# A change to a kernel

A Trainium2 kernel in Tile. Each change is traced through the code before it is run; then its result is given, and at the end why.

## The inputs

From the reference program:

~~~python
D_MODEL = 1024
BATCH = 1
SEQ = 256
DEPTH = 2
GRID_W = 64
CTX_LEN = 256
N_MIXERS = 2
N_EVEN = (DEPTH + 1) // 2
N_ODD = DEPTH // 2
CHUNK = 128
A_WIDTH = D_MODEL
A_GROUPS = 16
A_GROUP_CH = A_WIDTH // A_GROUPS
HEAD_DIM = 64
N_Q_HEADS = D_MODEL // HEAD_DIM
N_KV_HEADS = 4
Q_PER_KV = N_Q_HEADS // N_KV_HEADS
QKV_WIDTH = (N_Q_HEADS + 2 * N_KV_HEADS) * HEAD_DIM
WINDOW = 128
BLOCK = 128
ROPE_BASE = 10000.0
D_FF = (7 * D_MODEL) // 2
N_EXPERTS = 8
TOP_K = 2
EPS = 1e-6
NEG_INF = -1e30
kernel_name = 'hybrid_chunkmlp_swa_moe_dit'
_first_inputs = setup_inputs
_narrow_inputs = setup_inputs
~~~

The reference program's inputs, by name, type and shape:

~~~text
x: float32 [1, 256, 1024]
c: float32 [1, 1024]
ctx: float32 [1, 256, 1024]
c_ctx: float32 [1024]
ada_w: float32 [2, 1024, 6144]
ada_b: float32 [2, 6144]
norm_g: float32 [2, 2, 1024]
final_g: float32 [1024]
a_w_in: float32 [1, 1024, 2048]
a_v_g: float32 [1, 1024]
a_v_b: float32 [1, 1024]
a_w_s: float32 [1, 16, 128, 128]
a_b_s: float32 [1, 16, 128]
a_w_out: float32 [1, 1024, 1024]
b_w_qkv: float32 [1, 1024, 1536]
b_sink: float32 [1, 16]
b_w_out: float32 [1, 1024, 1024]
ffn_w_gate: float32 [1, 1024, 3584]
ffn_w_up: float32 [1, 1024, 3584]
ffn_w_down: float32 [1, 3584, 1024]
moe_w_router: float32 [1, 1024, 8]
moe_w_gate: float32 [1, 8, 1024, 3584]
moe_w_up: float32 [1, 8, 1024, 3584]
moe_w_down: float32 [1, 8, 3584, 1024]
~~~

## The kernel

This version passes the check below. Parts that the changes do not touch are left out, as marked.

~~~python
import numpy as np
import concourse.bass as bass
import concourse.tile as tile
from concourse import mybir
import concourse._compat as _compat
def _quiet(msg, *args, **kwargs):
    pass
_compat.warn_once_per_call_stack = _quiet
_compat.log.warn_once_per_call_stack = _quiet
F32 = mybir.dt.float32
F32R = mybir.dt.float32r
I32 = mybir.dt.int32
AF = mybir.ActivationFunctionType
OP = mybir.AluOpType
AX = mybir.AxisListType
PSUM = bass.MemoryType.PSUM
P = 128
D = 1024
DT = D // P
# ... lines 20 to 23 left out
DFF = 3584
FT = DFF // P
NE = 8
EPS = 1e-6
NEG = -1e30
GROUPS = 16
UNIT = 2048
# ... lines 31 to 34 left out
Q1S = 2
Q1H = 6
HK = 1, 2
HO = 0, 1
KM = 4
FEED = {(0, 'u', 0): 0, (1, 'g', 0): 2, (1, 'u', 0): 2, (5, 'g', 0): 2, (5, 'u', 0): 2}
# ... lines 41 to 59 stand in the diff
ADAF = (0, (5,)), (1, range(6))
ADA0 = 1, (4,)
ADA = 2
ADB = 1
SIDE = 10, 54, 2
FIRST = 3
NFIRST = 4
BEGIN = "v a a n00 w0 s1 c t3 t2 m00 s1 a q3 a q2 W1 f n10 a n01 n11 b m10 a a n21 m01 s1 s1 a n20 n30 n31 a m11 a s1 m21 n41 a n40 m31 a w1 n51 m20 m30 s1 s1 n50 a m40 a n60 s1 s1 a n61 m41 m51 a m50 m60 m61 n70 n71 m71 m70"
START = {mybir.EngineType.PE, mybir.EngineType.SP}
# ... lines 69 to 76 stand in the diff
    parts = []
    off = 0
    def add(name, a):
        nonlocal off
        a = np.asarray(a, np.float32).reshape(P, -1)
        CST[name] = (off, off + a.shape[1])
        off += a.shape[1]
        parts.append(a)
    add("ident", np.eye(P))
    add("before", i[:, None] < i[None, :])
    add("ones", np.ones((P, P)))
# ... lines 88 to 93 stand in the diff
    add("mask1", np.where(i[None, :] >= i[:, None], 0.0, NEG))
    half = 16
    inv = (np.float32(10000.0) ** (-np.arange(half, dtype=np.float32) / np.float32(half))).astype(np.float32)
    cos = np.zeros((256, 64), np.float32)
    sin = np.zeros((256, 64), np.float32)
    for a, pos in ((0, np.arange(256) // 64), (1, np.arange(256) % 64)):
# ... lines 100 to 107 left out
    return np.ascontiguousarray(np.concatenate(parts, axis=1))
CONST = constants()
def body(tc, nc, I, out, dbg=None):
# ... lines 111 to 113 left out
    V, A, PE = nc.vector, nc.scalar, nc.tensor
    from contextlib import ExitStack
    top = ExitStack()
    with top:
        con = top.enter_context(pool(name="con", bufs=1))
        psp = top.enter_context(pool(name="psum", bufs=1, space=PSUM))
        wst = top.enter_context(pool(name="wst", bufs=3))
        hpool = tc.tile_pool(name="hpool", bufs=1, side="right")
        hp = hpool.__enter__()
        cur = {}
        S2 = 10
        def s2t(dt=F32):
            return ph.tile([P, 512], dt, name="s2", bufs=S2)
        def wtile():
            return ph.tile([P, UNIT], F32R, name="w", bufs=4)
        def wpair():
            return [wtile() for _ in range(2)]
        def mm_ps(dt=F32):
            return psp.tile([P, 512], dt, name="mm", bufs=6)
        def tp_ps(dt=F32):
            return psp.tile([P, 512], dt, name="tp", bufs=2)
        def split(hi, lo, src):
            A.copy(hi, src)
            V.tensor_sub(lo, src, hi)
        def load_unit(src, shape):
            return fill(wst.tile([P, UNIT], F32, name="wst", bufs=3), src, shape)
        def view(t, shape):
            return t[:, :shape[0] * shape[1]].rearrange("p (a b) -> p a b", b=shape[1])
        def fill(t, src, shape):
            v = view(t, shape)
            cur["dma"] = nc.sync.dma_start(v, src).ins
            return v
        def weights(src, shape, load, pair, pieces):
            v = load(src, shape)
            hi, lo = (view(t, shape) for t in pair())
# ... lines 149 to 167 left out
        class Stream:
            def __init__(self, units, load=load_unit, pair=wpair, pieces=4):
                self.units = list(units)
                self.how = load, pair
                self.pieces = pieces
                self.ready = []
# ... lines 174 to 176 left out
            def ahead(self, n):
                while self.units and len(self.ready) < n:
                    self.prepare(self.how[1])
            def take(self, look=1):
                self.ahead(1)
                r = self.ready.pop(0)
                self.ahead(look)
                return r
        def by_rows(W, r0, k, c0, n):
            return W[r0:r0 + k * P, c0:c0 + n].rearrange("(k p) n -> p k n", p=P), (k, n)
        def mm3(ps, sh, sl, mh, ml, start, stop):
            PE.matmul(ps, sh, mh, start=start, stop=False)
            PE.matmul(ps, sh, ml, start=False, stop=False)
            cur["pe"] = PE.matmul(ps, sl, mh, start=False, stop=stop).ins
        ph = top.enter_context(pool(name="all", bufs=1))
        b16 = pool(name="dense", bufs=1, reuse_waits="tile")
# ... lines 193 to 197 left out
        def side_slot(dt, pattern, **kw):
            return ph.tile([P, 4096], dt, name="side", bufs=1).rearrange(pattern, **kw)
# ... lines 200 to 230 left out
        def C(name):
            a, b = CST[name]
            return cst[:, a:b] if b <= SHORT else cst2[:, a - SHORT:b - SHORT]
        ident = C("ident")
# ... lines 235 to 238 left out
        hc = ph.tile([P, DT, 256], F32, name="hc", bufs=1)
# ... lines 240 to 250 left out
        begin.enter_context(tc.manual_schedule(engines=START))
# ... lines 252 to 288 left out
        r0 = con.tile([P, 3, 4], F32, name="r0")
        half = con.tile([P, 4], F32, name="half")
        V.memset(half, -0.5)
        def rpow(out_, in_):
            nc.gpsimd.tensor_tensor(out_, in_, half[:, :in_.shape[-1]], op=OP.pow)
        def squares(c):
            A.activation(vv[:, c, :], xtok[c], AF.Square, accum_out=r0[:, 0, c:c + 1])
        def first_scale(i):
            cs_ = slice(2 * i, 2 * i + 2)
# ... lines 298 to 312 left out
        identr = con.tile([P, P], F32R, name="identr")
        V.tensor_copy(identr, ident)
        modT = [con.tile([P, 48, 2], F32, name=f"modT{l}") for l in range(2)]
        G = [[con.tile([P, DT, 2], F32, name=f"G{l}{n}") for n in range(2)] for l in range(2)]
        g2row = con.tile([P, D], F32, name="g2row")
# ... lines 318 to 325 left out
                t = wst.tile([P, UNIT], F32, name="wst")
# ... lines 327 to 372 left out
        def ada_sum(l, pairs):
            todo = []
            waiting = {}
            def total(ps, w, acc_):
                for s in range(2):
                    j = 32 * (2 * w + s)
                    PE.matmul(ps[j:j + 32, :], ones[:, :32], acc_[s], start=True, stop=True)
# ... lines 380 to 400 left out
            for pair in pairs:
                for w in range(2):
# ... lines 403 to 415 left out
                    def sums(pair=pair, w=w, acc_=acc_):
                        if w == 0:
                            waiting[pair] = mm_ps()
                        total(waiting[pair], w, acc_)
                        if w == 1:
                            todo.append((n + ADB, lambda: finish(waiting.pop(pair), 8 * pair)))
# ... lines 422 to 432 left out
        def mod(l, i, d, s):
            return modT[l][:, 8 * i + d, s:s + 1]
# ... lines 435 to 482 left out
        def project(hi, lo, evict, nfeed=0, look=1):
# ... lines 484 to 497 left out
        def project_heads(hi, lo, toks, evict, after_k=None):
# ... lines 499 to 544 left out
        first = ada_first()
# ... lines 546 to 586 left out
        vgv = wst.tile([P, UNIT], F32, name="wst")
# ... lines 588 to 677 left out
            def __init__(self, l, n):
                self.l, self.n = l, n
                self.r = {}
# ... lines 681 to 695 left out
        def ffn_down(a, hooks):
            u = []
            for run in (((0,), (1,)) if hooks else ((0, 1),)):
                sl = slice(HS[run[0]].start, HS[run[-1]].stop)
                for d in range(DT):
# ... lines 701 to 704 left out
                    with behind("dg"):
                        wh, wl = u[d // 4]
# ... lines 707 to 719 left out
        for g in range(7):
            a = slot(F32R, "p (i f t) -> p i f t", i=2, f=4)
            sg = {}
            def gate_up_mm(ps, u, f, k, sl):
                fs = slice(f * P, f * P + P)
# ... lines 725 to 773 left out
        def rope(ps, c, nh):
            w = nh * 64
            t1 = s2t()
            t2 = s2t()
# ... lines 778 to 820 left out
        def scores(b, g):
# ... lines 822 to 828 left out
            p_ = pp[b][2 * g:2 * g + 2]
# ... lines 830 to 840 left out
            hs = slice(4 * kvh + 2 * g, 4 * kvh + 2 * g + 2)
            V.scalar_tensor_tensor(mx[:, 2, :], mx[:, 0, :], 0.125, nsink[:, hs], op0=OP.mult, op1=OP.min)
            V.tensor_add(mx[:, 3, :], sinkb[:, hs], mx[:, 2, :])
            for i in range(2):
                A.activation(p_[i], sc[i], AF.Exp, bias=mx[:, 2, i:i + 1], scale=0.125,
                             accum_out=mx[:, 4, i:i + 1])
# ... lines 847 to 902 left out
        oT = side_slot(F32R, "p (i d t) -> p i d t", i=2, d=DT)
        pp = {}
        ops = {"P": query_products, "E": query_evict, "S": scores, "T": transposed, "V": values}
        for o, *arg in ATTEND.split():
            ops[o](*map(int, arg))
# ... lines 908 to 941 stand in the diff
        def stages():
            i = len(loaded)
            for n in FIRSTS[FIRSTS.index("side1") + 1:]:
                i += 1
                yield n
            while True:
                for n in RAW + ("yh",) + FIRSTS:
                    if n != "wx" and (n not in ("yh", "side1") or i < YHU):
# ... lines 950 to 962 stand in the diff
                if n in early:
                    return in_halves(fill(early[n], src, shape))
                p = {"wst": wst, "wst3": cur.get("wst3")}[n]
                return in_halves(fill(p.tile([P, UNIT], F32, name=n, bufs=BUFS[n]), src, shape))
# ... lines 967 to 1005 stand in the diff
        ws = s2t()[:, :DT * NE].rearrange("p (k e) -> p k e", k=DT)
        V.tensor_mul(ws, wr, modT[1][:, 24:32, 0:1].to_broadcast([P, DT, NE]))
        V.tensor_mul(wrg, wr, G[1][1][:, :, 0:1].to_broadcast([P, DT, NE]))
        V.tensor_reduce(wrb[:, 0, :], ws.rearrange("p k e -> p e k"), axis=AX.X, op=OP.add)
        pb = mm_ps()
# ... lines 1011 to 1013 left out
        acct = {(c, h): s2t() for c in range(2) for h in range(2)}
        def acc(c, h):
            return sums[:, c, 512 * h:512 * h + 512]
# ... lines 1017 to 1039 left out
        extra = pool(name="wst3", bufs=1, side="right", reuse_waits="tile")
        cur["wst3"] = extra.__enter__()
        lg = con.tile([P, 2, NE], F32, name="lg")
        side = ph.tile([P, 4096], F32, name="side", bufs=1)
        early["side0"], early["side1"] = side[:, :UNIT], side[:, UNIT:]
        sums = early["side1"].rearrange("p (c d) -> p c d", c=2)
# ... lines 1046 to 1068 stand in the diff
        ta = s2t()[:, :4 * NE * NE].rearrange("p (c a b) -> p c a b", c=2, a=NE)
        route = ExitStack()
        route.enter_context(tc.manual_schedule(engines=ROUTE))
        for c in range(2):
            V.scalar_tensor_tensor(lg[:, c, :], lgp[:, NE * c:NE * c + NE], rt[:, c:c + 1], wrb[:, 1, :],
                                   op0=OP.mult, op1=OP.add)
        before, tied = ta[:, :, :, NE:], ta[:, :, :, :NE]
        V.tensor_tensor(tied, other, mine, op=OP.is_equal)
        V.tensor_tensor(before, other, mine, op=OP.is_gt)
        V.tensor_mul(tied, tied, low)
        V.tensor_reduce(rank, ta, axis=AX.X, op=OP.add)
        V.tensor_scalar(sel, rank, 1.5, None, op0=OP.is_lt)
        V.scalar_tensor_tensor(selr, rank, 1.5, rt.unsqueeze(2).to_broadcast([P, 2, NE]), op0=OP.is_lt, op1=OP.mult)
        g2ps = [mm_ps() for _ in range(2)]
        with tc.issue_after(cur["pe"]):
            for m in range(2):
                cur["pe"] = PE.matmul(g2ps[m], ones, gains[m], start=True, stop=True).ins
            for m in range(2):
                A.copy(g2row[:, 512 * m:512 * m + 512], g2ps[m])
        keep_warm(WARM[0])
        pp_ = mm_ps()
        PE.matmul(pp_[:, 0:16], C("before"), sel.rearrange("p c e -> p (c e)"), start=True, stop=False)
        cur["pe"] = PE.matmul(pp_[:, 8:16], ones, sel[:, 0, :], start=False, stop=True).ins
# ... lines 1092 to 1097 stand in the diff
            for c in range(2):
                A.activation(gates[:, c, :], lg[:, c, :], AF.Exp, bias=rs[:, c, 0:1], scale=1.0)
            yield
            V.tensor_mul(gates, gates, sel)
            V.tensor_reduce(rs[:, :, 1], gates, axis=AX.X, op=OP.add)
            V.reciprocal(rs[:, :, 2], rs[:, :, 1])
            V.tensor_mul(gates, gates, rs[:, :, 2:3].to_broadcast([P, 2, NE]))
            pc = tp_ps()
# ... lines 1106 to 1139 stand in the diff
                tmp = s2t()[:, :n * P]
                ps = mm_ps() if first and d0 % 4 else tp_ps()
                for a in range(n):
                    for c in range(2):
                        h, d = divmod(d0 + a, 4)
                        PE.matmul(ps[:, a * P:(a + 1) * P], acct[c, h][:, d * P:(d + 1) * P], oh[:, c, :],
                                  start=(c == 0), stop=(c == 1))
                yield
                for a in range(n):
                    dst, src, g, b = tmp[:, a * P:(a + 1) * P], ps[:, a * P:(a + 1) * P], G[1][1][:, d0 + a, 0:1], mod(1, 3, d0 + a, 0)
                    if first and a:
                        V.tensor_scalar(dst, src, g, b, op0=OP.mult, op1=OP.add)
                    else:
                        A.activation(dst, src, AF.Identity, bias=b, scale=g)
                tmp = tmp.rearrange("p (d s) -> p d s", s=P)
                A.copy(xg[:, 0, d0:d0 + n, :], tmp)
                held.append((d0, tmp))
                if not first or d0:
                    low(xg, *held.pop(0))
                yield
            if first:
                low(xg, *held.pop(0))
                moe_stream.ahead(NHALF)
# ... lines 1163 to 1193 stand in the diff
        def unit():
            while extras:
                try:
                    next(extras[0])
                    break
# ... lines 1199 to 1255 stand in the diff
                yield
                yield
                pb = tp_ps()
                PE.matmul(pb, ones, dg, start=True, stop=True)
                yield
                V.tensor_copy(dst[:, 512 * m:512 * m + 512], pb)
        def output_tiles():
            t = ph.tile([P, UNIT], F32, name="w", bufs=4)
            RB["fg"], RB["junk"] = t[:, :D], t[:, D:]
            pt = tp_ps()
            PE.transpose(pt[:, 0:DT], fgrow, ident[0:DT, 0:DT])
            yield
            fgT = con.tile([P, DT], F32, name="fgT")
            V.tensor_copy(fgT, pt[:, 0:DT])
# ... lines 1270 to 1400 stand in the diff
        "a_w_out", "b_w_qkv", "b_sink", "b_w_out", "ffn_w_gate", "ffn_w_up", "ffn_w_down", "moe_w_router", "moe_w_gate",
        "moe_w_up", "moe_w_down"]
# ... lines 1403 to 1409 stand in the diff
         for n in _INS + ["consts"]}
    out = nc.dram_tensor("out_0_dram", (1, 256, D), F32, kind="ExternalOutput").ap()
    with tile.TileContext(nc) as tc:
        body(tc, nc, I, out)
    r = _run(nc, [arrays], core_ids=[0])
    return r.results[0]["out_0_dram"]
~~~

## The check

Each version is built for the chip and then run in the instruction-level simulator with its race detector on. The run must end, and the outputs must be finite and agree with the reference within bounds. A version can fail by a data race, a semaphore race, a deadlock, NaN or inf, wrong values, a read of memory that it has not written, or a refusal by the build. The simulator fills memory that was never written with NaN and refuses most reads of bytes that still belong to an earlier tile. Tile gives a tile its slot at its first write; tiles of one tag take their slots in the order in which the code first writes them, while other ready work may be reordered; a deadlock over slots is found when the kernel is built.

## Change 1, to the kernel above

~~~diff
--- before.py
+++ after.py
@@ -41,19 +41,16 @@
 KS = 2
 KH = 4
 TK = 1, 2
-HALVES = ((0, 512), (512, 512))
-LAST = ((0, 512), (512, 256), (768, 256))
 ROUTE = {mybir.EngineType.DVE, mybir.EngineType.Activation}
 MOE = {mybir.EngineType.DVE, mybir.EngineType.Activation, mybir.EngineType.PE}
 LOOK = 2
 NHALF = 5
-LHEND = 8, 2
 HB = 5
 FIRSTS = ('wst',) * 3 + ('xgb0', 'side0', 'wx', 'wst3', 'hx', 'side1', 'xgb1')
 FILLS = 'wst wst hx0 wst xgb0 side0 wx wst3 hx1 side1'
 LH = 5
-RAW = ('wst5', 'hc', 'wst2', 'wst4')
-ORDER = ('xgb0', 'xgb1', 'wst5', 'hc', 'wst2', 'wst4', 'yh')
+RAW = ('wsx', 'wst5', 'hc', 'wst2', 'wst4')
+ORDER = ('wsx', 'xgb0', 'xgb1', 'wst5', 'hc', 'wst2', 'wst4', 'yh')
 PLACE = ('xgb', 'wst2', 'wst4', 'wst5', 'sg', 'at', 'yh')
 TACT = 0, 2
 ATTEND = "P0 P1 E0 E1 S00 S01 P2 S10 E2 S11 P3 E3 S20 T03 T01 S21 T00 T02 T11 S30 T12 T13 T10 S31 S40 V0 T23 S41 T21 T20 T22 V1 T32 S50 S51 T30 T33 V2 T31 T41 S60 S61 T42 V3 T40 T43 S70 S71 T52 T53 T51 T50 V4 T60 T62 V5 T70 T61 T73 T63 T72 T71 V6 V7"
@@ -69,8 +66,12 @@
 WARM = 4, 4
 YHU = 40
 GY = 2
-GB = 2
 TMM = (3,)
+MODES = "LLSLLSLS"
+SMALL = 64
+SLOTCAP = [P if m == "L" else SMALL for m in MODES]
+SLOTRANK = [-1] + [MODES[:s].count("S") if m == "S" else MODES.count("S") + MODES[1:s].count("L")
+                   for s, m in enumerate(MODES) if s]
 CST = {}
 def constants():
     i = np.arange(P)
@@ -88,6 +89,8 @@
     add("iota", np.broadcast_to(i[None, :], (P, P)))
     global SHORT
     e = np.arange(NE)
+    add("slotrank", np.broadcast_to(np.array(SLOTRANK)[None, :], (P, NE)))
+    add("slotcap", np.broadcast_to(np.array(SLOTCAP)[None, :], (P, NE)))
     add("lower", np.broadcast_to((e[None, :] < e[:, None]).reshape(1, -1), (P, NE * NE)))
     SHORT = off
     add("mask0", np.where(i[None, :] <= i[:, None], 0.0, NEG))
@@ -908,34 +911,59 @@
         b16.__exit__(None, None, None)
         moe = pool(name="moe", bufs=1, reuse_waits="tile")
         mp = moe.__enter__()
-        NCH = DFF // 512
-        Mg, Mu, Md = I["moe_w_gate"][0], I["moe_w_up"][0], I["moe_w_down"][0]
-        def expert_units():
-            for i in range(NE * NCH):
-                e, j = divmod(i, NCH)
-                last = i == NE * NCH - 1
-                n = 4 if last else 1
-                gate, up = ([by_rows(W[e], 512 * kh, 4, 512 * j, 512) for kh in range(2)] for W in (Mg, Mu))
-                e, j = divmod(i - 1, NCH)
-                down = [by_rows(Md[e], 512 * j + 256 * f2, 2, 0, D) for f2 in range(2)] if i else []
-                for u in gate + up + down:
-                    yield *u, n
-            for c0, n in LAST:
-                yield *by_rows(Md[NE - 1], DFF - 512, 4, c0, n), 4
-        SIZES = {"xgb": 2 * UNIT, "sg": UNIT // 2, "at": UNIT // 2}
+        CH = (1024, 1024, 1024, 512)
+        ids = {}
+        class Expert:
+            def __init__(self, mode, col, arrays, e=None):
+                self.mode, self.col, self.arrays, self.e = mode, col, arrays, e
+                self.ya = None
+            def slice(self, which, r0, k, c0, n):
+                W = I["moe_w_" + which][0]
+                if self.e is not None:
+                    return by_rows(W[self.e], r0, k, c0, n)[0]
+                return W[bass.ds(slot_expert(self.col), 1), r0:r0 + k * P, c0:c0 + n].rearrange("e (k p) n -> p (e k) n", p=P)
+        def slot_expert(s):
+            if not ids:
+                regs = nc.values_load_multi_w_load_instructions(ordi[0:1, 0:NE], engines=[mybir.EngineType.SP],
+                                                                min_val=0, max_val=NE - 1)[1]
+                ids.update(enumerate(regs))
+            return ids[s]
+        def expert_units(exs):
+            last = None
+            for ex in exs:
+                c0 = 0
+                for w in CH:
+                    k = 2 * 1024 // w
+                    for which in ("gate", "up"):
+                        for r0 in range(0, D, k * P):
+                            yield ex, (which, r0, k, c0, w), (k, w)
+                    if last is not None:
+                        yield from down_units(*last)
+                    last = ex, c0, w
+                    c0 += w
+            yield from down_units(*last)
+        def down_units(ex, c0, w):
+            for r0 in range(c0, c0 + w, 2 * P):
+                yield ex, ("down", r0, 2, 0, D), (2, D)
+        SIZES = {"xgb": 2 * UNIT, "sg": UNIT // 2}
         def fill_halves(tiles, src, shape):
             k, n = shape
             return [fill(t, src[:, k // 2 * i:k // 2 * (i + 1)], (k // 2, n)) for i, t in enumerate(tiles)]
         def in_halves(v):
             k = v.shape[1] // 2
             return [v[:, :k], v[:, k:]]
-        first_units = list(expert_units())
+        order = [Expert(m, s, None, None if s else 0) for s, m in enumerate(MODES)]
+        first_units = list(expert_units(order))
         units = list(first_units)
         early = {n: mp.tile([P, SIZES.get(n, UNIT)], F32, name=n, bufs=1) for n in PLACE}
         early["xgb0"], early["xgb1"] = early["xgb"][:, :UNIT], early["xgb"][:, UNIT:]
         early["hc"] = ph.tile([P, UNIT], F32, name="hc", bufs=1)
-        loaded = [fill_halves([early[t] for t in ("sg", "at")], *first_units[0][:2])]
-        loaded += [in_halves(fill(early[n], *u[:2])) for n, u in zip(ORDER, first_units[1:])]
+        early["wsx"] = ph.tile([P, UNIT], F32, name="wsx", bufs=1)
+        def source(u):
+            ex, what, shape = u
+            return ex.slice(*what), shape
+        loaded = [fill_halves([early["sg"], early["at"][:, :UNIT // 2]], *source(first_units[0]))]
+        loaded += [in_halves(fill(early[n], *source(u))) for n, u in zip(ORDER, first_units[1:])]
         last_early = cur["dma"]
         count = {"load": 0, "pair": 0}
         BUFS = {"wst": 3, "wst3": 1}
@@ -950,13 +978,14 @@
                         i += 1
                         yield n
         stage = stages()
-        def moe_load(src, shape):
+        def moe_load(u):
             i = count["load"]
             count["load"] += 1
             if i < len(loaded):
                 return loaded[i]
-            return stage_load(next(stage), src, shape, i < 24)
-        def stage_load(n, src, shape, behind_):
+            return stage_load(next(stage), u, i < 24)
+        def stage_load(n, u, behind_):
+            src, shape = source(u)
             with tc.issue_after(last_early) if behind_ else ExitStack():
                 if n == "hx":
                     return fill_halves(early["hx"], src, shape)
@@ -967,39 +996,41 @@
         class Halves:
             def __init__(self, units):
                 self.units = list(units)
-                self.pieces = None
                 self.ready = []
                 self.raw = None
             def half(self):
                 if self.raw is None:
-                    src, shape, pieces = self.units.pop(0)
-                    self.raw = [moe_load(src, shape), shape, self.pieces or pieces]
-                v, (k, n), pieces = self.raw
+                    u = self.units.pop(0)
+                    self.raw = [moe_load(u), u[2], u[0].mode]
+                v, (k, n), mode = self.raw
                 src = v.pop(0)
+                if not v:
+                    self.raw = None
+                if mode == "S":
+                    self.ready.append(src)
+                    return
                 i = count["pair"]
                 count["pair"] += 1
                 t = wtile() if i % NHALF >= NHALF - 2 else mp.tile([P, UNIT], F32R, name="wd", bufs=NHALF - 2)
                 size = k // 2 * n
                 hi, lo = (t[:, j * size:(j + 1) * size].rearrange("p (a b) -> p a b", b=n) for j in range(2))
-                m = max(k // 2 // max(pieces // 2, 1), 1)
-                for j in range(0, k // 2, m):
-                    split(hi[:, j:j + m], lo[:, j:j + m], src[:, j:j + m])
+                split(hi, lo, src)
                 self.ready.append((hi, lo))
-                if not v:
-                    self.raw = None
             def ahead(self, n):
                 while len(self.ready) < n and (self.units or self.raw):
                     self.half()
-            def take(self, look=None):
+            def take(self):
                 self.ahead(2)
                 r = [self.ready.pop(0) for _ in range(2)]
-                self.ahead(LH if len(self.units) > LHEND[0] else LHEND[1])
+                self.ahead(LH)
                 return r
+        def raw_row(u, k):
+            m = u[0].shape[1]
+            return u[k // m][:, k % m, :]
         def row(u, k):
             m = u[0][0].shape[1]
             return [t[:, k % m, :] for t in u[k // m]]
         moe_stream = Halves(first_units)
-        moe_stream.pieces = 4
         moe_stream.ahead(NHALF - 2)
         wrg = con.tile([P, DT, NE], F32, name="wrg")
         wrb = con.tile([P, 2, NE], F32, name="wrb")
@@ -1046,23 +1077,21 @@
         early["wx"] = ph.tile([P, UNIT], F32, name="w", bufs=4)
         early["hx"] = [ph.tile([P, UNIT // 2], F32, name=f"hx{i}", bufs=1) for i in range(2)]
         fills = FILLS.split()
-        split_unit = units[len(loaded) + [n for n in fills if n != "hx0"].index("hx1")]
+        split_unit = source(units[len(loaded) + [n for n in fills if n != "hx0"].index("hx1")])
         parts = []
         for n in fills:
             if n[:2] == "hx":
-                src, (k, n_) = split_unit[:2]
+                src, (k, n_) = split_unit
                 i = int(n[2])
                 with tc.issue_after(last_early):
                     parts.append(fill(early["hx"][i], src[:, k // 2 * i:k // 2 * (i + 1)], (k // 2, n_)))
                 if i:
                     loaded.append(parts)
             else:
-                loaded.append(stage_load(n, *units[len(loaded)][:2], True))
+                loaded.append(stage_load(n, units[len(loaded)], True))
         rank = con.tile([P, 2, NE], F32, name="rank")
-        sel = con.tile([P, 2, NE], F32, name="sel")
-        selr = con.tile([P, 2, NE], F32, name="selr")
-        gates = con.tile([P, 2, NE], F32, name="gates")
-        pos = con.tile([P, 2, NE], F32, name="pos")
+        routed = con.tile([P, 4, 2, NE], F32, name="routed")
+        pos, sel, selr, gates = (routed[:, i] for i in range(4))
         low = C("lower").rearrange("p (a b) -> p a b", a=NE).unsqueeze(1).to_broadcast([P, 2, NE, NE])
         other = lg.unsqueeze(2).to_broadcast([P, 2, NE, NE])
         mine = lg.unsqueeze(3).to_broadcast([P, 2, NE, NE])
@@ -1092,6 +1121,9 @@
         keep_warm(WARM[1])
         V.tensor_copy(pos, pp_[:, 0:16].rearrange("p (c e) -> p c e", c=2))
         mosti = con.tile([P, 1], I32, name="mosti")
+        ordi = con.tile([P, NE], I32, name="ordi")
+        capE = con.tile([P, NE], F32, name="capE")
+        slots = con.tile([P, 4, 2, NE], F32, name="slots")
         def gating():
             rs = con.tile([P, 2, 4], F32, name="rs")
             V.tensor_reduce(rs[:, :, 0], lg, axis=AX.X, op=OP.max, negate=True)
@@ -1106,34 +1138,60 @@
             PE.matmul(pc[:, 0:8], ones, sel[:, 0, :], start=True, stop=False)
             PE.matmul(pc[:, 0:8], ones, sel[:, 1, :], start=False, stop=True)
             yield
-            most = con.tile([P, 1], F32, name="most")
-            V.tensor_reduce(most, pc[:, 0:8], axis=AX.X, op=OP.max)
-            V.tensor_copy(mosti, most)
-        class Pair:
-            pass
-        def pair(e0, base):
-            r = Pair()
-            r.xg = {}
-            r.pos = []
+            cnt = con.tile([P, NE], F32, name="cnt")
+            V.tensor_copy(cnt, pc[:, 0:8])
+            ranks = con.tile([P, NE], F32, name="ranks")
+            low = C("lower").rearrange("p (a b) -> p a b", a=NE)
+            tb = s2t()[:, :2 * NE * (NE - 1)].rearrange("p (a b) -> p a b", a=NE)
+            less, tied = tb[:, :, :NE - 1], tb[:, :, NE - 1:]
+            theirs = cnt[:, 1:].unsqueeze(1).to_broadcast([P, NE, NE - 1])
+            own = cnt.unsqueeze(2).to_broadcast([P, NE, NE - 1])
+            V.tensor_tensor(tied, theirs, own, op=OP.is_equal)
+            V.tensor_tensor(less, theirs, own, op=OP.is_lt)
+            V.tensor_mul(tied, tied, low[:, :, 1:])
+            V.tensor_reduce(ranks, tb, axis=AX.X, op=OP.add)
+            V.memset(ranks[:, 0:1], -1.0)
+            yield
+            M = con.tile([P, NE, NE], F32, name="M")
+            V.tensor_tensor(M, ranks.unsqueeze(1).to_broadcast([P, NE, NE]),
+                            C("slotrank").unsqueeze(2).to_broadcast([P, NE, NE]), op=OP.is_equal)
+            tm = s2t().rearrange("p (a s e) -> p a s e", a=NE, s=NE)
+            V.tensor_tensor(tm, routed.rearrange("p q c e -> p (q c) e").unsqueeze(2).to_broadcast([P, NE, NE, NE]),
+                            M.unsqueeze(1).to_broadcast([P, NE, NE, NE]), op=OP.mult)
+            V.tensor_reduce(slots.rearrange("p q c s -> p (q c) s"), tm, axis=AX.X, op=OP.add)
+            yield
+            t = s2t()
+            t1, t2 = (t[:, i * 64:i * 64 + 64].rearrange("p (a b) -> p a b", a=NE) for i in range(2))
+            o = t[:, 128:128 + NE]
+            V.tensor_tensor(t1, M, C("iota")[:, :NE].unsqueeze(1).to_broadcast([P, NE, NE]), op=OP.mult)
+            V.tensor_reduce(o, t1, axis=AX.X, op=OP.add)
+            V.tensor_copy(ordi, o)
+            V.tensor_tensor(t2, M.rearrange("p s e -> p e s"), C("slotcap").unsqueeze(1).to_broadcast([P, NE, NE]), op=OP.mult)
+            V.tensor_reduce(capE, t2, axis=AX.X, op=OP.add)
+            yield
+            over = t[:, 160:160 + NE]
+            V.tensor_sub(over, cnt, capE)
+            V.tensor_reduce(t[:, 180:181], over, axis=AX.X, op=OP.max)
+            V.tensor_scalar(t[:, 181:182], t[:, 180:181], 0.5, None, op0=OP.is_gt)
+            V.tensor_copy(mosti, t[:, 181:182])
+        def one_hot(oh, ex, value, n=P, dup=False):
+            i = C("iota")[:, :n]
+            if dup:
+                i = i.unsqueeze(1).to_broadcast([P, P // n, n])
             for c in range(2):
-                p_ = pos[:, c, e0:e0 + 2]
-                if base:
-                    pb = con.tile([P, 2], F32, name="posb", bufs=4)
-                    V.tensor_scalar(pb, p_, float(-base), None, op0=OP.add)
-                    p_ = pb
-                r.pos.append(p_)
-            return r
-        def one_hot(oh, r, e, value):
-            for c in range(2):
-                V.tensor_scalar(oh[:, c, :], C("iota"), r.pos[c][:, e % 2:e % 2 + 1], value[:, c, e:e + 1],
+                o = oh[:, c, :].rearrange("p (a b) -> p a b", b=n) if dup else oh[:, c, :]
+                V.tensor_scalar(o, i, ex.arrays[0][:, c, ex.col:ex.col + 1], ex.arrays[value][:, c, ex.col:ex.col + 1],
                                 op0=OP.is_equal, op1=OP.mult)
-        def gather(r, e, first=False):
+        def gather(ex, first=False):
+            if ex.mode == "S":
+                yield from gather_small(ex)
+                return
             oh = s2t()[:, :2 * P].rearrange("p (c s) -> p c s", c=2)
-            one_hot(oh, r, e, selr)
+            one_hot(oh, ex, 2)
             for _ in range(GY):
                 yield
             xg = wtile().rearrange("p (i d s) -> p i d s", i=2, d=DT)
-            r.xg[e % 2] = xg
+            ex.xg = xg
             n = 2 if first else 4
             held = []
             for d0 in range(0, DT, n):
@@ -1163,31 +1221,48 @@
         def low(xg, d0, tmp):
             n = tmp.shape[1]
             V.tensor_sub(xg[:, 1, d0:d0 + n, :], tmp, xg[:, 0, d0:d0 + n, :])
-        def gather_back(r, e0):
-            oh = s2t(F32R).rearrange("p (e c s) -> p e c s", c=2, e=2)
-            for e in range(2):
-                one_hot(oh[:, e], r, e0 + e, sel)
+        def gather_small(ex):
+            oh = s2t()[:, :2 * SMALL].rearrange("p (c s) -> p c s", c=2)
+            one_hot(oh, ex, 2, SMALL)
             for _ in range(GY):
                 yield
-            r.oht = s2t(F32R).rearrange("p (e t) -> p e t", e=2)
-            pt = tp_ps(F32R)
-            for e in range(2):
-                for c in range(2):
-                    PE.transpose(pt[:, (2 * e + c) * P:(2 * e + c + 1) * P], oh[:, e, c, :], identr)
+            ex.xg = s2t().rearrange("p (d s) -> p d s", d=DT)
+            ps = tp_ps()
+            for d0 in range(0, DT, 4):
+                for d in range(d0, d0 + 4):
+                    for c in range(2):
+                        h, i = divmod(d, 4)
+                        PE.matmul(ps[:, d * SMALL:(d + 1) * SMALL], acct[c, h][:, i * P:(i + 1) * P], oh[:, c, :],
+                                  start=(c == 0), stop=(c == 1))
+                yield
+            for d0 in range(0, DT, 4):
+                for d in range(d0, d0 + 4):
+                    A.activation(ex.xg[:, d, :], ps[:, d * SMALL:(d + 1) * SMALL], AF.Identity,
+                                 bias=mod(1, 3, d, 0), scale=G[1][1][:, d, 0:1])
+                yield
+        def gather_back(ex):
+            small = ex.mode == "S"
+            dt = F32 if small else F32R
+            oh = s2t(dt)[:, :2 * P].rearrange("p (c s) -> p c s", c=2)
+            one_hot(oh, ex, 1, SMALL if small else P, small)
+            for _ in range(GY):
+                yield
+            ex.oht = s2t(dt)[:, :2 * P]
+            pt = tp_ps(dt)
+            for c in range(2):
+                PE.transpose(pt[:, c * P:(c + 1) * P], oh[:, c, :], ident if small else identr)
             yield
-            A.copy(r.oht, pt.bitcast(F32).rearrange("p (e t) -> p e t", e=2))
-            r.gs = con.tile([P, 2], F32, name="gs", bufs=2)
+            A.copy(ex.oht, pt[:, :2 * P].bitcast(F32))
+            ex.gs = con.tile([P, 1], F32, name="gs", bufs=2)
             pg = tp_ps()
-            for e in range(2):
-                for c in range(2):
-                    PE.matmul(pg[:, 8 * e:8 * e + 8], oh[:, e, c, :].bitcast(F32), gates[:, c, :], start=(c == 0), stop=(c == 1))
+            for c in range(2):
+                PE.matmul(pg[:, :NE], oh[:, c, :].bitcast(F32), ex.arrays[3][:, c, :], start=(c == 0), stop=(c == 1))
             yield
-            for e in range(2):
-                V.tensor_copy(r.gs[:, e:e + 1], pg[:, 8 * e + e0 + e:8 * e + e0 + e + 1])
-        moe_stream.pieces = None
+            V.tensor_copy(ex.gs, pg[:, ex.col:ex.col + 1])
         RB = {}
-        first_pair = pair(0, 0)
-        for _ in gather(first_pair, 0, True):
+        for ex in order:
+            ex.arrays = [(slots if ex.col else routed)[:, i] for i in range(4)]
+        for _ in gather(order[0], True):
             pass
         route.close()
         extras = []
@@ -1199,57 +1274,89 @@
                 except StopIteration:
                     extras.pop(0)
             return moe_stream.take()
-        def gate_up(e, r, ps, between=None):
-            for kh in range(2):
-                if kh == 1 and between is not None:
-                    between()
+        def gate_up(ex, w):
+            per = 2 * 1024 // w
+            if ex.mode == "S":
+                ps = mm_ps()
+                hw = w // 2
+                for k0 in range(0, DT, per):
+                    u = unit()
+                    for k in range(k0, k0 + per):
+                        for h in range(2):
+                            PE.matmul(ps[64 * h:64 * h + 64, :hw], ex.xg[:, k, :], raw_row(u, k - k0)[:, hw * h:hw * h + hw],
+                                      start=(k == 0), stop=(k == DT - 1))
+                return [ps[:, :hw]]
+            ps = [mm_ps() for _ in range(w // 512)]
+            for k0 in range(0, DT, per):
                 u = unit()
-                for k4 in range(4):
-                    k = 4 * kh + k4
-                    xg = r.xg[e % 2]
-                    mm3(ps, xg[:, 0, k, :], xg[:, 1, k, :], *row(u, k4), k == 0, k == DT - 1)
-        def act_t(a, at):
-            pt = tp_ps()
-            for f in range(4):
-                PE.transpose(pt[:, f * P:f * P + P], a[:, f * P:f * P + P], ident)
-            at = [t.rearrange("p (f s) -> p f s", f=4) for t in at]
-            split(*at, pt.rearrange("p (f s) -> p f s", f=4))
+                for k in range(k0, k0 + per):
+                    wh, wl = row(u, k - k0)
+                    for c in range(w // 512):
+                        cs_ = slice(512 * c, 512 * c + 512)
+                        mm3(ps[c], ex.xg[:, 0, k, :], ex.xg[:, 1, k, :], wh[:, cs_], wl[:, cs_], k == 0, k == DT - 1)
+            return ps
+        def transposed_rows(ex, w):
+            a = RB["sg"]
+            if ex.mode == "S":
+                pt = tp_ps()
+                n = w // 2
+                for f in range(n // P):
+                    PE.transpose(pt[:, f * P:f * P + P], a[:, f * P:f * P + P], ident)
+                at = s2t()
+                A.copy(at[:, :n], pt[:, :n])
+                return at.rearrange("p (f h s) -> p f h s", h=2, s=SMALL)
+            at = RB["at"].rearrange("p i (f s) -> p i f s", s=P)
+            for b in range(w // 512):
+                pt = tp_ps()
+                for f in range(4):
+                    PE.transpose(pt[:, f * P:f * P + P], a[:, (4 * b + f) * P:(4 * b + f + 1) * P], ident)
+                split(at[:, 0, 4 * b:4 * b + 4, :], at[:, 1, 4 * b:4 * b + 4, :], pt.rearrange("p (f s) -> p f s", f=4))
             return at
-        def columns(e):
-            return LAST if e == NE - 1 else HALVES
-        def down(e, j, at, ya):
-            for i in range(2):
-                u = unit()
-                for f2 in range(2):
-                    f = 2 * i + f2
-                    wh, wl = row(u, f2)
-                    for y, (c0, w) in zip(ya, columns(e)):
-                        mm3(y[:, :w], at[0][:, f, :], at[1][:, f, :], wh[:, c0:c0 + w], wl[:, c0:c0 + w],
-                            j == 0 and f == 0, j == NCH - 1 and f == 3)
-        def combine(e, r, ya, initial):
-            if "yh" not in RB:
-                RB["yh"] = mp.tile([P, 2, 2, 512], F32R, name="yh", bufs=1)
-            y = [scaled(e, r, ya[h], 512 * h, 512) for h in range(2)]
+        def down(ex, j, w, at):
+            nf = w // P
+            if ex.ya is None:
+                ex.ya = [mm_ps() for _ in range(1 if ex.mode == "S" else 2)]
+            for f in range(nf):
+                if f % 2 == 0:
+                    u = unit()
+                start, stop = (j, f) == (0, 0), (j, f) == (len(CH) - 1, nf - 1)
+                if ex.mode == "S":
+                    for h in range(2):
+                        PE.matmul(ex.ya[0][64 * h:64 * h + 64, :], at[:, f % (nf // 2), f // (nf // 2), :],
+                                  raw_row(u, f % 2)[:, 512 * h:512 * h + 512], start=start, stop=stop)
+                    continue
+                wh, wl = row(u, f % 2)
+                for c in range(2):
+                    cs_ = slice(512 * c, 512 * c + 512)
+                    mm3(ex.ya[c], at[:, 0, f, :], at[:, 1, f, :], wh[:, cs_], wl[:, cs_], start, stop)
+        def scaled(ex, c):
+            y = s2t()
+            g2 = g2small if ex.mode == "S" else g2row[:, 512 * c:512 * c + 512]
+            V.scalar_tensor_tensor(y, ex.ya[c], ex.gs, g2, op0=OP.mult, op1=OP.mult)
+            return y
+        def scattered(ps, ex, y, c, h):
+            hs = slice(SMALL * h, SMALL * h + SMALL)
+            PE.matmul(ps, ex.oht[hs, c * P:(c + 1) * P], y[hs, :], start=True, stop=True)
+        def combine(ex, initial):
+            y = [scaled(ex, c) for c in range(len(ex.ya))]
             def steps():
-                for h in range(2):
-                    split(RB["yh"][:, h, 0], RB["yh"][:, h, 1], y[h])
-                    yield
+                if ex.mode == "L":
+                    for h in range(2):
+                        split(RB["yh"][:, h, 0], RB["yh"][:, h, 1], y[h])
+                        yield
                 for h in range(2):
                     ps = [tp_ps(), mm_ps()]
                     for c in range(2):
+                        if ex.mode == "S":
+                            scattered(ps[c], ex, y[0], c, h)
+                            continue
                         for i in range(2):
-                            PE.matmul(ps[c], r.oht[:, e % 2, c * P:(c + 1) * P], RB["yh"][:, h, i],
-                                      start=(i == 0), stop=(i == 1))
+                            PE.matmul(ps[c], ex.oht[:, c * P:(c + 1) * P], RB["yh"][:, h, i], start=(i == 0), stop=(i == 1))
                     yield
                     for c in range(2):
                         V.tensor_add(acc(c, h), acct[c, h] if initial else acc(c, h), ps[c])
                     yield
             extras.append(steps())
-        def scaled(e, r, y_, c0, w):
-            y = s2t()
-            V.scalar_tensor_tensor(y[:, :w], y_[:, :w], r.gs[:, e % 2:e % 2 + 1], g2row[:, c0:c0 + w],
-                                   op0=OP.mult, op1=OP.mult)
-            return y
         def broadcast_row(dst, column):
             for m in range(2):
                 dg = diagonals(column, m)
@@ -1270,131 +1377,88 @@
             yield from broadcast_row(RB["fg"], lambda d: fgT[:, d:d + 1])
             RB["out"] = ph.tile([P, 2, D], F32, name="w", bufs=4)
             RB["fs"] = con.tile([P, 2, 8], F32, name="fs")
-        def last_down(e, at, ya, r):
+        def normalized(c, each=lambda h: None):
             fs, o = RB["fs"], RB["out"]
-            for y, (c0, w) in zip(ya, LAST):
-                u = moe_stream.take()
-                for f in range(4):
-                    mm3(y[:, :w], at[0][:, f, :], at[1][:, f, :], *row(u, f), False, f == 3)
-            ys = []
-            def rows(g):
-                c0, w = LAST[g]
-                y = scaled(e, r, ya[g], c0, w)
-                if g == len(LAST) - 1:
-                    ys.append(([r.oht.bitcast(F32)], [y[:, :w]]))
-                else:
-                    yh = RB["yh"][:, g % 2, :, :w]
-                    split(yh[:, 0], yh[:, 1], y[:, :w])
-                    ys.append(([r.oht] * 2, [yh[:, 0], yh[:, 1]]))
-            def part(g, c):
-                c0, w = LAST[g]
-                return acc(c, c0 // 512)[:, c0 % 512:c0 % 512 + w]
-            def add(g, c):
-                w = LAST[g][1]
-                ps = tp_ps() if g % 2 == 0 else mm_ps()
-                n = len(ys[g][0])
-                for i, (m, y) in enumerate(zip(*ys[g])):
-                    PE.matmul(ps[:, :w], m[:, e % 2, c * P:(c + 1) * P], y, start=(i == 0), stop=(i == n - 1))
-                V.tensor_add(part(g, c), part(g, c), ps[:, :w])
-                A.activation(RB["junk"][:, 512 * c:512 * c + w], part(g, c), AF.Square, accum_out=fs[:, c, g:g + 1])
-            def total(g, c):
-                f = fs[:, c, :]
-                if g == 0:
-                    V.tensor_scalar(f[:, 4:5], f[:, 0:1], 1.0 / D, EPS, op0=OP.mult, op1=OP.add)
-                else:
-                    V.scalar_tensor_tensor(f[:, 4 + g:5 + g], f[:, g:g + 1], 1.0 / D, f[:, 3 + g:4 + g],
-                                           op0=OP.mult, op1=OP.add)
-            def send(c, h):
+            for h in range(2):
+                each(h)
+                A.activation(RB["junk"][:, 512 * c:512 * c + 512], acc(c, h), AF.Square, accum_out=fs[:, c, h:h + 1])
+            V.tensor_scalar(fs[:, c, 4:5], fs[:, c, 0:1], 1.0 / D, EPS, op0=OP.mult, op1=OP.add)
+            V.scalar_tensor_tensor(fs[:, c, 5:6], fs[:, c, 1:2], 1.0 / D, fs[:, c, 4:5], op0=OP.mult, op1=OP.add)
+            rpow(fs[:, c, 7:8], fs[:, c, 5:6])
+        def written(c):
+            fs, o = RB["fs"], RB["out"]
+            for h in range(2):
                 hs = slice(512 * h, 512 * h + 512)
+                V.scalar_tensor_tensor(o[:, c, hs], acc(c, h), fs[:, c, 7:8], RB["fg"][:, hs], op0=OP.mult, op1=OP.mult)
                 nc.sync.dma_start(out[0, c * P:(c + 1) * P, hs], o[:, c, hs])
-            def scale(c, h):
-                f, hs = fs[:, c, 7:8], slice(512 * h, 512 * h + 512)
-                if c or h:
-                    V.scalar_tensor_tensor(o[:, c, hs], acc(c, h), f, RB["fg"][:, hs], op0=OP.mult, op1=OP.mult)
-                else:
-                    A.activation(o[:, c, hs], o[:, c, hs], AF.Copy, scale=f)
-                send(c, h)
-            with tc.issue_after(cur["pe"]), tc.manual_schedule(engines=ROUTE):
-                for g in range(3):
-                    rows(g)
-                for g in range(3):
-                    add(g, 0)
-                add(0, 1)
-                total(0, 0)
-                total(1, 0)
-                add(1, 1)
-                total(2, 0)
-                rpow(fs[:, 0, 7:8], fs[:, 0, 6:7])
-                add(2, 1)
-                V.tensor_mul(o[:, 0, 0:512], acc(0, 0), RB["fg"][:, 0:512])
-                for g in range(3):
-                    total(g, 1)
-                rpow(fs[:, 1, 7:8], fs[:, 1, 6:7])
-                scale(0, 0)
-                scale(0, 1)
+        def chunk(ex, j, w, pend):
+            ps = gate_up(ex, w)
+            if "sg" not in RB:
+                RB["sg"] = mp.tile([P, 1024], F32, name="sg", bufs=1)
+                RB["at"] = mp.tile([P, 2, 1024], F32R, name="at", bufs=1)
+            if pend is not None:
+                at = transposed_rows(pend[0], pend[2])
+            a = [RB["sg"][:, 512 * i:512 * i + p.shape[-1]] for i, p in enumerate(ps)]
+            for x, p in zip(a, ps):
+                A.activation(x, p, AF.Silu)
+            ps = gate_up(ex, w)
+            for x, p in zip(a, ps):
+                V.tensor_mul(x, x, p)
+            if pend is not None:
+                down(*pend, at)
+                if pend[1] == len(CH) - 1:
+                    if "yh" not in RB:
+                        RB["yh"] = mp.tile([P, 2, 2, 512], F32R, name="yh", bufs=1)
+                    combine(pend[0], pend[0] is order[0])
+        def run(exs):
+            pend = None
+            for i, ex in enumerate(exs):
+                for j, w in enumerate(CH):
+                    if j == 1:
+                        extras.append(gather_back(ex))
+                        if i == NE - 1 and ex is order[-1]:
+                            extras.append(output_tiles())
+                    if j == 2 and i + 1 < len(exs):
+                        extras.append(gather(exs[i + 1]))
+                    chunk(ex, j, w, pend)
+                    pend = ex, j, w
+            at = transposed_rows(ex, w)
+            down(*pend, at)
+        g2small = con.tile([P, 512], F32, name="g2small")
+        with tc.manual_schedule(engines=MOE):
+            extras.append(gating())
+            for h in range(2):
+                A.copy(g2small[64 * h:64 * h + 64, :], g2row[64 * h:64 * h + 64, 512 * h:512 * h + 512])
+            run(order)
+            ex = order[-1]
+            y = scaled(ex, 0)
+            ps = {(c, h): tp_ps() if h else mm_ps() for c in range(2) for h in range(2)}
+            for c in range(2):
                 for h in range(2):
-                    scale(1, h)
-        def experts(base):
-            pend = None
-            r = None
-            if base:
-                moe_stream.units = list(expert_units())
-            n = 0
-            if not base:
-                extras.append(gating())
-            order = ExitStack()
-            order.enter_context(tc.manual_schedule(engines=MOE))
-            for e in range(NE):
-                if e == 0:
-                    r = first_pair
-                    if base:
-                        r = pair(e, base)
-                        for _ in gather(r, e):
-                            pass
-                elif e % 2 == 0:
-                    r = following
-                ya = None
-                for j in range(NCH):
-                    if j == NCH - 2 and e < NE - 1:
-                        following = r if e % 2 == 0 else pair(e + 1, base)
-                        extras.append(gather(following, e + 1))
-                    pg = mm_ps()
-                    last = (e, j) == (NE - 1, NCH - 1)
-                    at = []
-                    def transposed_rows():
-                        at.append(act_t(pend[2], RB["at"]))
-                    soon = pend is not None and last
-                    gate_up(e, r, pg, transposed_rows if soon else None)
-                    if "sg" not in RB:
-                        RB["sg"] = mp.tile([P, 2, 512], F32, name="sg", bufs=1)
-                        at_ = mp.tile([P, 2, 512], F32R, name="at", bufs=1)
-                        RB["at"] = [at_[:, i] for i in range(2)]
-                    a = RB["sg"][:, n % 2]
-                    A.activation(a, pg, AF.Silu)
-                    if pend is not None and not soon:
-                        transposed_rows()
-                    pu = mm_ps()
-                    gate_up(e, r, pu)
-                    V.tensor_mul(a, a, pu)
-                    if e % 2 == 0 and j == GB:
-                        extras.append(gather_back(r, e))
-                    if (e, j) == (NE - 1, 1):
-                        extras.append(output_tiles())
-                    if pend is not None:
-                        down(pend[0], pend[1], at[0], pend[4])
-                        if pend[1] == NCH - 1:
-                            combine(pend[0], pend[3], pend[4], base == 0 and pend[0] == 0)
-                    if j == 0:
-                        ya = [mm_ps() for _ in columns(e)]
-                    pend = (e, j, a, r, ya)
-                    n += 1
-            at = act_t(pend[2], [s2t(F32R) for _ in range(2)])
-            order.close()
-            last_down(NE - 1, at, ya, r)
-        experts(0)
-        mreg = nc.values_load(mosti[0:1, 0:1], min_val=0, max_val=256)
-        with tc.If(mreg > P):
-            experts(P)
+                    scattered(ps[c, h], ex, y, c, h)
+            for c in range(2):
+                normalized(c, lambda h: V.tensor_add(acc(c, h), acc(c, h), ps[c, h]))
+            for c in range(2):
+                written(c)
+        over = nc.values_load(mosti[0:1, 0:1], min_val=0, max_val=1)
+        with tc.If(over > 0):
+            past = con.tile([P, 2, NE], F32, name="past")
+            V.tensor_sub(past, pos, capE.unsqueeze(1).to_broadcast([P, 2, NE]))
+            rest = [Expert("L", e, [past, sel, selr, gates], e) for e in range(NE)]
+            moe_stream.units = list(expert_units(rest))
+            with tc.manual_schedule(engines=MOE):
+                for _ in gather(rest[0]):
+                    pass
+                run(rest)
+                combine(rest[-1], False)
+                extras.append(output_tiles())
+                while extras:
+                    for _ in extras.pop(0):
+                        pass
+                for c in range(2):
+                    normalized(c)
+                for c in range(2):
+                    written(c)
         extra.__exit__(None, None, None)
         moe.__exit__(None, None, None)
 _INS = ["x", "c", "ctx", "c_ctx", "ada_w", "ada_b", "norm_g", "final_g", "a_w_in", "a_v_g", "a_v_b", "a_w_s", "a_b_s",
@@ -1403,7 +1467,7 @@
 def kernel(**inputs):
     import concourse.bacc as _bacc
     from concourse.bass_utils import run_bass_kernel_spmd as _run
-    nc = _bacc.Bacc("TRN2", target_bir_lowering=False, num_devices=1)
+    nc = _bacc.Bacc("TRN2", target_bir_lowering=False, num_devices=1, dynamic_dma_scratch_size=1024)
     arrays = {f"in_{n}_dram": np.ascontiguousarray(inputs[n]) for n in _INS}
     arrays["in_consts_dram"] = CONST
     I = {n: nc.dram_tensor(f"in_{n}_dram", arrays[f"in_{n}_dram"].shape, F32, kind="ExternalInput").ap()
~~~

### Trace

1. Hunks in order.
 - Constants: HALVES, LAST, LHEND, GB go. RAW and ORDER gain `'wsx'` in front. MODES, SLOTCAP and SLOTRANK arrive.
 - CST gains `slotrank` and `slotcap`.
 - Expert units: CH chunks, class `Expert`, register-indexed slices, `early["wsx"]` in `ph`, `at` 2048 floats.
 - `moe_load`, `stage_load`, `Halves`: units carry the expert; mode "S" hands the raw slot to PE.
 - Fills: `split_unit` through `source`. `routed` replaces four tiles.
 - `gating`: ranks, permutation M, `slots`, `ordi`, `capE`, overflow flag.
 - `one_hot`, `gather`, `gather_small`, `gather_back`: per expert, 64-row form.
 - `gate_up`, `transposed_rows`, `down`, `combine`: tags mm, tp, s2, sg, at, yh.
 - Tail: `normalized`, `written`, `run`, and the `If` on overflow.
 - Build: `dynamic_dma_scratch_size=1024`.

2. Space. Growth: wsx 8192, `at` from 4096 to 8192, so 4096, g2small 2048. Small tiles: slots 256, M 256, ordi, capE, cnt, ranks 32 each, past 64: 704. Constants 64. Sum 15104 bytes, less posb and most (about 160). The Trainium skill's SBUF page puts the descriptor scratch at 16 KiB per partition; if the new argument sets that size to 1024 bytes, 15360 are released. Growth stays under that. The total itself cannot be formed, but no overflow follows from the printed lines.

3. Unit count. For w=1024, k=2: gate 4 units and up 4; for w=512: 2 and 2. Expert 0 has 28 gate/up and 14 down units, 42 as before. `loaded` starts at 1+8=9 units. FILLS without hx0 adds 9, making 18. hx1 has index 7, so `split_unit` is unit 16, and `len(loaded)` is 9+7=16 when hx1 is appended. These agree.

4. Does SP read `ordi` before it is written? Expert 0 has e=0, so `by_rows` is used. Slot 1's first unit is number 40 (28 plus 12 down). `gating` is first in `extras` and ends by about the sixth `unit()` call; `ordi` is written at the fifth step. Prefetch is LH=5 halves, three units. `slot_expert` is first called after that write in code order, so Tile carries the dependency. Closed by `extras.append(gating())` before `run(order)`.

5. Ranks. `tb` is [P,8,14]: seven `is_lt`, seven tie entries; `low[:, :, 1:]` matches columns 1 to 7. Experts 1..7 get distinct ranks 0..6 and expert 0 gets -1. MODES has S at 2, 5, 7: ranks 0,1,2. L at 1, 3, 4, 6: ranks 3+0, 3+1, 3+2, 3+3. Each row of M has one 1. The product [P,8,8,8] is 512 floats, one s2 tile. Legal DVE operands, all SBUF.

6. Small-mode matmuls. `ps[64 * h:64 * h + 64, :hw]` for h=0,1 opens two groups in one bank. The Trainium skill's PSUM page makes the cleared region the bank times the quadrants written, and groups in different quadrants are independent; partitions 0-63 and 64-127 share none. `gather_small` closes each column group before opening the next, and clearing bits leaves data. `scattered` uses K=64 rows at 0 and 64 and puts its four results in separate tiles. No collision found.

7. PSUM tags: an L chunk holds two gate banks, then two up banks, and two `ya`: six of six mm. `ya` is requested in `down` after `V.tensor_mul(x, x, p)` has used the up banks. Tight, with an end to each wait in program order.

8. Early slots. Which unit sits where, and who refills it? New order: unit 0 in sg/at, unit 1 in wsx, unit 2 in xgb0, unit 3 in xgb1. Before: unit 1 was in xgb0. FILLS is unchanged: `wst wst hx0 wst xgb0 ...`, so its fourth unit, number 9+3=12, is written by `fill(early["xgb0"], ...)` when that line is reached in code order.

9. Which halves are read before that fill? `moe_stream.ahead(NHALF - 2)` takes three: unit 0 both, unit 1 first (now from wsx). The next printed call is `moe_stream.ahead(NHALF)` in `gather`, after the fills. Unit 2 is halves 4 and 5, counted from zero. `loaded[2]` only holds a view of xgb0; `split` reads it when `half()` runs, which comes after the refill. Tile orders accesses in code order, so the refill does not wait for those later reads, and they see unit 12's bytes.

10. Would the same have harmed the version before? There unit 1 (halves 2 and 3) sat in xgb0, and the printed lines read only half 2 first. That code passes, so something in the left-out lines (1011-1013, 1017-1039) reads half 3 earlier or renames the slot. Those lines are unseen. If they prepare further halves, the bound is the pair storage: three `wd` slots plus two of `w`, five halves, numbers 0 to 4, because nothing is consumed before the first `gate_up`. Half 5, the second half of unit 2, cannot be among them: its `i % NHALF` is 0, so it needs a `wd` slot still held by half 0. So early preparation sufficient for unit 1 is not sufficient for unit 2. Only a rebinding of `early["xgb0"]` in unseen lines would save it.

11. Consequence. Unit 2 is gate rows 512-767 of expert 0, chunk 0; unit 12 is a down unit (8 gate/up units 0-7, then gate/up of chunk 1 8-15), corrected: unit 12 is an up unit of chunk 1. Its shape (2,1024) equals unit 2's, so finite weights of a different matrix enter the gate sum. No NaN, no unordered pair, no unwritten byte.

12. Remaining places. `side1` as staging stops at YHU=40, before `combine` of expert 0 writes `acc`. `yh` likewise. For S slots raw halves stay in staging until PE reads them; about 14 slots rotate against three units of prefetch, so no circular wait appears. The overflow branch subtracts `capE` from `pos`, and negative values match no iota entry. `g2small` copies stay on their partitions. s2 peaks near its ten: four `acct`, xg, next gather's oh and tmp, oht, at; tight but ending.

13. Weighing. Arithmetic, PSUM layout and slot counts of the new path hold. The shifted ORDER against unchanged FILLS is the one place that the printed lines do not close and that a bound on pair slots makes worse. It would give finite wrong weights in expert 0. The forecast is wrong values, with uncertainty from the unseen lines.

Verdict before the run: it gives wrong values (chance of passing: 42 in 100).

### Result

The version passed the check.

## Why change 1 passed

A near version deadlocked:

~~~text
DeadlockException: Deadlock detected!
Tile tp_13577 (needed by I-13578, InstMatmult from kernel.py::1312) is waiting for a slot of tag 'tp' (without tag= or offset=, a tile's tag is its name) of pool 'psum' (bufs=2); all of that tag's slots are held by tp_13548, tp_13570.
Tile w_13555 (needed by I-13556, InstTensorCopy from kernel.py::139) is waiting for a slot of tag 'w' (without tag= or offset=, a tile's tag is its name) of pool 'all' (bufs=4); all of that tag's slots are held by w_13018, w_13087, w_13264, w_13508.
[cut]
~~~

From that version to this one:

~~~diff
--- before.py
+++ after.py
@@ -1452,4 +1452,5 @@
                 run(rest)
                 combine(rest[-1], False)
+                extras.append(output_tiles())
                 while extras:
                     for _ in extras.pop(0):
~~~

The place most easily broken is tag `w` in the overflow branch, which the build must schedule whatever the inputs; whether the branch executed in the check is not shown. `output_tiles` takes two of the four `w` slots: `RB["fg"]` with `RB["junk"]`, and `RB["out"]`. Inside `run`, the guard `ex is order[-1]` is false for every expert of `rest`, so `run(rest)` makes no new output tiles.

In the near version the branch's `normalized` and `written` therefore used the tiles of the main run, whose last use came after all of `run(rest)`. All experts of `rest` are "L": each takes a `w` slot for `xg`, and two of every five weight halves take one too. The message shows `w_13555` waiting for a `split` copy with four holders; likely two are the old output tiles. The wait on `tp` for a transpose in the "L" path of `transposed_rows` is likely a consequence, with evacuations queued behind the blocked copy.

The line `extras.append(output_tiles())` after `combine(rest[-1], False)` rebinds the tiles, so the old ones end with the main tail. In the main run they are made during the last expert, which is "S" and takes no `w` slot for `xg` or weights. The deciding rule, that a slot stays held until its tile's last use, agrees with the message, which lists the holders but not their last uses.

On a chip. No chip run of this version is shown, and a pass in the simulator leaves that open.

The trace in hindsight. Step 8 placed the units correctly. Steps 9 to 11, and step 13 with them, inferred from `fill(early["xgb0"], ...)` that unit 2 is overwritten before it is read; the failure forecast from this did not come. Step 10 itself conceded that the deciding lines are unseen, yet the forecast rested on them. Its bound is not forced by the slots alone: code may prepare a half before a pair slot is free, since Tile gives the slot at the first write and the write can wait. The pass shows only that the outputs agree with the reference within bounds; it does not show that the whole of unit 2 is read before the refill.

Step 12 visited the overflow branch but tested only `past`, and counted `s2`, not `w`. The printed guard `ex is order[-1]`, `bufs=4`, and the `w` tiles in `output_tiles` and `gather` would have shown that the branch needs its own output tiles, and that the appended line supplies them.

To carry over. When a second pass reuses a loop after result tiles were allocated from the loop's own rotating tag, check whether those tiles are allocated afresh after the second loop or are kept alive across it.
